# A change to a kernel

A Trainium2 kernel in raw Bass. Each change is traced through the code before it is run; then its result is given, and at the end why.

## The inputs

From the reference program:

~~~python
D_MODEL = 1024
BATCH = 1
SEQ = 512
DEPTH = 2
CHUNK = 64
N_MIXERS = 2
FOX_HEADS = 8
FOX_HEAD_DIM = D_MODEL // FOX_HEADS
Q_BLOCK = 128
RET_HEADS = 4
RET_QK_DIM = D_MODEL // RET_HEADS
RET_V_DIM = 2 * D_MODEL // RET_HEADS
D_FF = -(-8 * D_MODEL // (3 * 256)) * 256
ROPE_BASE = 10000.0
EPS = 1e-6
N_FOX_LAYERS = (DEPTH + 1) // 2
N_RET_LAYERS = DEPTH // 2
N_NSA_LAYERS = (DEPTH + N_MIXERS - 1) // N_MIXERS
N_DIFF_LAYERS = DEPTH // N_MIXERS
REL_BUCKETS = 32
REL_MAX_DIST = 128
N_BIAS_MAPS = 16
NSA_HEADS = 16
NSA_GROUPS = 4
NSA_HPG = NSA_HEADS // NSA_GROUPS
NSA_HEAD_DIM = D_MODEL // NSA_HEADS
NSA_WIDTH = NSA_HEADS * NSA_HEAD_DIM
NSA_KV = NSA_GROUPS * NSA_HEAD_DIM
CMP_BLOCK = 32
CMP_STRIDE = 16
CMP_HIDDEN = 2 * NSA_HEAD_DIM
SEL_BLOCK = 64
SEL_TOPK = 8
WINDOW = 512
NSA_QBLOCK = 64
NSA_SPLIT_SIZES = [NSA_WIDTH] + [NSA_KV] * 6 + [3 * NSA_HEADS, NSA_WIDTH]
NSA_IN = sum(NSA_SPLIT_SIZES)
DIFF_HEADS = 8
DIFF_HALF = D_MODEL // (2 * DIFF_HEADS)
def setup_inputs(seed=0):
    out = dict(first_inputs(seed))
    for name, value in second_inputs(seed + 1).items():
        if name != "x":
            out[name + "_2"] = value
    return out
def setup_inputs(seed=0):
    import zlib
    import numpy as np
    out = dict(_drawn_inputs(seed))
    spreads = {}
    factors = {}
    for name, (base, spread) in spreads.items():
        noise = np.random.default_rng([zlib.crc32(name.encode()), seed]).standard_normal(out[name].shape)
        drawn = base * np.exp(spread * noise) if base else spread * noise
        out[name] = __import__('jax').numpy.asarray(drawn.astype(out[name].dtype))
    for name, factor in factors.items():
        out[name] = (out[name] * factor).astype(out[name].dtype)
    return out
~~~

## The kernel

This version passes the check below. Parts that the changes do not touch are left out, as marked.

~~~python
import math
from contextlib import ExitStack
import numpy as np
import concourse.bass as bass
from concourse import mybir
F32 = mybir.dt.float32
F32R = mybir.dt.float32r
ACT = mybir.ActivationFunctionType
ALU = mybir.AluOpType
AX = mybir.AxisListType
S = 512
D = 1024
FF = 2816
EPS = 1e-6
NEG = -1e30
# ... lines 16 to 20 left out
def bucket(lag):
    if lag < 16:
        return lag
    return 15 + sum(lag >= b for b in BUCKET_STARTS)
def constants():
# ... lines 26 to 32 left out
    for j in range(1024):
# ... lines 34 to 36 left out
        else:
            onehot[32, j] = NEG
# ... lines 39 to 52 left out
def weight_chunks():
    chunks = []
    def block8(name, *cols):
        nk = 1024 // sum(n for _, n in cols)
# ... lines 57 to 120 left out
    def up(self, name, *keys, step=1):
        v = self.count.get(name, 0) + step
        self.count[name] = v
        for key in keys:
            self.value[name, key] = v
        self.newest[name.split("_")[0]] = (name, v)
        return self.sem(name), step
    def at(self, name, key):
        if self.counting:
            return self.sem(name), 0
        return self.sem(name), self.value[name, key]
# ... lines 132 to 143 left out
        self.do, self.met = engine, {}
# ... lines 145 to 147 left out
    def wait_ge(self, sem, value):
        if value and self.met.get(id(sem), 0) < value:
            self.met[id(sem)] = value
            self.do.wait_ge(sem, value)
# ... lines 152 to 159 left out
def memory(nc, ctx, I, C, out, scratch, kept):
    M = Memory()
    M.I, M.C, M.scratch = I, C, scratch
# ... lines 163 to 178 left out
    M.X = sb(ctx, "x", [128, 4, D])
# ... lines 180 to 206 left out
    with ExitStack() as stack:
        M.ffn = [ffn()]
        M.norm["n2"] = norm_rows(stack)
        b = M.bias = Memory()
# ... lines 211 to 225 left out
    with ExitStack() as hold:
        a = M.nsa = Memory()
        a.Q0 = sb(hold, "qn", [128, 8, S], F32R)
        with ExitStack() as stack:
# ... lines 230 to 245 left out
            a.sc, a.scs = [sb(stack, "sc", [128, 4, 32]) for _ in range(2)], [sb(stack, "scs", [128, 4, 4]) for _ in range(2)]
# ... lines 247 to 267 left out
def chunk_views(M, n):
    _, _, nk, cols = CHUNKS[n]
    width = sum(k for _, k in cols)
# ... lines 271 to 279 left out
def cmp_blocks(i):
    return 7 + 8 * i
def lag_bias(buf, row, first, n):
    return bass.AP(tensor=buf[:, :].tensor, offset=first, ap=[[row, 128], [-1, n]])
def turned(norm):
# ... lines 285 to 289 left out
def sp_program(sp, T, M):
    at, up = T.at, T.up
    def load_x(t):
        sp.do.dma_start(M.X[:, t, :], M.x_rows[:, t, :]).then_inc(*up(f"x{t}", "x", step=16))
    def load_weights(n):
        name, r0, nk, cols = CHUNKS[n]
        width = sum(k for _, k in cols)
# ... lines 297 to 315 left out
    for t in range(4):
        sp.wait_ge(*at("dve_x", ("post1", t)))
        sp.do.dma_start(M.out_rows[:, t, :], M.X[:, t, :]).then_inc(*up("out", t, step=16))
# ... lines 319 to 327 left out
    at, up, I = T.at, T.up, M.I
# ... lines 329 to 344 left out
def pool_fox(pool, T, M):
    at, up, f = T.at, T.up, M.fox
# ... lines 347 to 349 left out
    for h in range(8):
# ... lines 351 to 355 left out
        for r in (64, 96):
            pool.do.tensor_scalar(f.Lc[j][r:r + 8, :], M.ident[r:r + 8, r + h:r + h + 1].to_broadcast([8, S]),
                                  -1.0, None, ALU.mult).then_inc(*up("pool_lr", h))
    T.note("pool", "fox attention")
    T.note("pool", "fox")
def pool_bias(pool, T, M):
    at, up, b = T.at, T.up, M.bias
    pool.wait_ge(*at("pool_gain", "n2"))
    pool.do.memset(b.tab[32:33, :], 1.0).then_inc(*up("pool_one", "tab"))
    pool.do.dma_start(b.tab[0:32, :], M.I["rel_bias_table_2"]).then_inc(*up("ldtab", "tab", step=16))
    pool.do.dma_start(b.oh[:, :], M.C["c_bucket"]).then_inc(*up("ldoh", "oh", step=16))
    pool.wait_ge(*at("dve_rv", 1))
    pool.do.dma_start(M.scratch, b.rv[:, :]).then_inc(*up("ldscr", "scratch", step=16))
    T.note("pool", "ffn0")
def pool_ret(pool, T, M):
    at, up, r = T.at, T.up, M.ret
    stage_begins(pool, T, "ffn0")
    pool.wait_ge(*at("ldscr", "scratch"))
    pool.do.dma_start(r.DT[:, :, :], M.C["c_decay"]).then_inc(*up("lddt", "decay", step=16))
    for n, name in enumerate(("c_cos", "c_sin")):
        pool.do.dma_start(r.cs[:, n, :], M.C[name]).then_inc(*up("ldcs", "turns", step=16))
    c = 0
    for half in range(2):
        for w in range(2):
            for f in (0, 2):
                n, tb = half * 4 + f, r.tmp[c % 2]
                pool.wait_ge(*at("dve_rope", (w, n + 1, "sin")))
                pool.do.tensor_tensor(r.qk[w][:, n, :], r.qk[w][:, n, :], tb[:, 1, :], ALU.subtract).then_inc(*up("pool_rope", (w, n)))
                pool.wait_ge(*at("dve_rope", (w, n + 1, "cos")))
                pool.do.tensor_tensor(r.qk[w][:, n + 1, :], r.qk[w][:, n + 1, :], tb[:, 0, :], ALU.add).then_inc(
                    *up("pool_rope", (w, n + 1), ("pair", c)))
                c += 1
    T.note("pool", "ret attention")
    T.note("pool", "ret gates")
    T.note("pool", "ret")
def pool_nsa(pool, T, M):
    at, up, a, I = T.at, T.up, M.nsa, M.I
    T.note("pool", "ffn1")
    T.note("pool", "nsa heads")
    stage_begins(pool, T, "ffn1")
    pool.do.dma_start(a.any[:, :], M.C["c_any"]).then_inc(*up("ldany", "any", step=16))
    pool.do.dma_start(M.kept, M.X[:, :, :]).then_inc(*up("stx", "kept", step=16))
    def load_bt(h):
        src = bass.AP(tensor=M.scratch.tensor, offset=M.scratch.offset + h * 1024 + 384, ap=[[1, 128], [1, 512]])
        pool.wait_ge(*at("ldscr", "scratch"))
        if h >= 4:
            pool.wait_ge(*at("act_exp", ("nsa", h - 4, 1, 3)))
        pool.do.dma_start(a.BT[h % 4][:, :], src).then_inc(*up(f"bt{h % 4}", h, step=16))
    def load_w1(n):
        src = I[f"nsa_cmp_w1_{n}_2"][0].rearrange("(t p) n -> p t n", p=128)
        for c in range(2):
            pool.do.dma_start(M.xn[c][:, :].rearrange("p (t n) -> p t n", t=8), src[:, 8 * c:8 * c + 8, :]).then_inc(
                *up(f"ldw1{n}", "w1", step=16))
    for h in range(4):
        load_bt(h)
    for w in range(2):
        pool.do.memset(a.kvc[w][64:128, 0:4, 511:512], 0.0).then_inc(*up("pool_pad", (w, 0)))
        pool.wait_ge(*at("pool_pad", (w, 0)))
        pool.do.memset(a.kvc[w][:, 4, :], 0.0).then_inc(*up("pool_pad", (w, 1)))
        pool.wait_ge(*at("pool_pad", (w, 1)))
    for w, n in enumerate("kv"):
        pool.do.dma_start(a.per[:, w, :], I[f"nsa_cmp_pe_{n}_2"][0]).then_inc(*up("ldpe", "pe", step=16))
    for w, n in enumerate("kv"):
        for c in range(2):
            pool.do.dma_start(a.w2[:, w, c * 64:c * 64 + 64], I[f"nsa_cmp_w2_{n}_2"][0]).then_inc(*up("ldw2", "w2", step=16))
    pool.wait_ge(*at("stx", "kept"))
    pool.do.memset(a.vcmp[:, :, :, :], 0.0).then_inc(*up("pool_pad", "values"))
    pool.wait_ge(*at("pe_turned", ("n4", 2, 1)))
    pool.wait_ge(*at("pe_turned", ("n4", 3, 1)))
    load_w1("k")
    pool.wait_ge(*at("pe_cmp", ("hidden", 0)))
    load_w1("v")
    def weigh(n):
        h, br, i = nsa_tile(n)
        buf, cell = a.rows[n % 8][:, 0:128 * (i + 1)], M.smalls[:, n % CELLS, 2:3]
        pool.wait_ge(*at("dve_gate", "any"))
        pool.wait_ge(*at("dve_recip", ("nsa", n)))
        pool.do.tensor_scalar(buf, buf, cell, a.gate[:, i, 3 * h + 1 + br:3 * h + 2 + br], ALU.mult, ALU.mult).then_inc(
            *up("pool_weigh", n))
    def scores(n):
        h = n // 8
        x, y = a.sc[h % 2], a.scs[h % 2]
# ... lines 438 to 443 stand in the diff
            pool.do.tensor_tensor(y[:, :, 2], y[:, :, 2], a.gate[:, :, 3 * h], ALU.mult).then_inc(*up("pool_cmp", (h, "gate")))
# ... lines 445 to 456 stand in the diff
        if 0 <= n - 1 < 128:
            weigh(n - 1)
        if 0 <= n - 10 < 128:
            after(n - 10)
    T.note("pool", "nsa attention")
def pool_residual(pool, T, M):
    stage_begins(pool, T, "nsa attention")
    for t in range(4):
        pool.do.dma_start(M.X[:, t, :], M.kept[:, t, :]).then_inc(*T.up(f"ldx{t}", "back", step=16))
def pool_diff(pool, T, M):
    at, up, d, I = T.at, T.up, M.diff, M.I
    T.note("pool", "nsa")
    stage_begins(pool, T, "nsa")
    for n, m in enumerate(("q1", "k1", "q2", "k2")):
        pool.do.dma_start(d.lq[:, n, :], I[f"diff_lambda_{m}_2"][0].partition_broadcast(128)).then_inc(*up("ldlq", "lq", step=16))
    pool.do.dma_start(d.subr[:, :], I["diff_subln_2"][0].rearrange("(t p) -> t p", p=128)).then_inc(*up("ldsub", "row", step=16))
    def load_bt(h):
        for m in range(2):
            k = 2 * h + m
            src = bass.AP(tensor=M.scratch.tensor, offset=M.scratch.offset + k * 1024 + 384, ap=[[1, 128], [1, 512]])
            if h >= 2:
                pool.wait_ge(*at("act_exp", ("diff", 4 * (h - 2) + 3, m)))
            pool.do.dma_start(d.BT[k % 4][:, :], src).then_inc(*up(f"btd{k % 4}", k, step=16))
    def weigh(n):
        i = n % 4
        b0, r0 = d.rows[n % 6][:, 0:128 * (i + 1)], M.smalls[:, 2 * n % CELLS, 2:3]
        r1 = M.smalls[:, (2 * n + 1) % CELLS, 2:3]
        if i < 3:
            pool.wait_ge(*at("dve_recip", ("diff", n, 0)))
            pool.do.tensor_scalar(b0, b0, r0, None, ALU.mult).then_inc(*up("pool_weigh", ("diff", n, 0)))
        pool.wait_ge(*at("dve_recip", ("diff", n, 1)))
        pool.wait_ge(*at("dve_lam", "lambda"))
        pool.do.tensor_scalar(r1, r1, d.lam[:, 4:5], None, ALU.mult).then_inc(*up("pool_weigh", ("diff", n, 1)))
    for n in range(32 + 1):
        if n == 0:
            load_bt(0)
        if n < 32 and n % 4 == 1 and n // 4 + 1 < 8:
            load_bt(n // 4 + 1)
        if n >= 1:
            weigh(n - 1)
    T.note("pool", "diff")
def halves(M):
    return lambda k: (M.HTh[:, k, :], M.HTl[:, k, :])
def pe_bank(pe, T, b):
    for name, key in pe.free[b]:
        pe.wait_ge(*T.at(name, key))
def pe_weights(pe, T, n):
    pe.wait_ge(*T.at("act_hi", n))
    pe.wait_ge(*T.at("dve_lo", n))
def pe_product(pe, T, M, tag, mode, rows, operand, ready, width, freed, late=None):
    banks = T.bank[tag] = pe.banks4()
    n_out = max(1, width // 128) if mode == "F" else 4
    if late:
        pe_late(pe, T, M, late)
    k0 = 0
    while k0 < rows:
        n = pe.use
        pe.use += 1
        wh, wl, nk = chunk_views(M, n)
        first, last = k0 == 0, k0 + nk == rows
        for o in range(n_out):
            b = banks[o]
            if first:
                pe_bank(pe, T, b)
            pe_weights(pe, T, n)
            for k in range(nk):
                for name, key in ready(k0 + k, None if mode == "F" else o):
                    pe.wait_ge(*T.at(name, key))
                h, l = operand(k0 + k)
                if mode == "F":
                    f1 = min(width, o * 128 + 128)
                    x, y = wh[:, k, o * 128:f1], wl[:, k, o * 128:f1]
                    dst, parts = M.bank[b][0:f1 - o * 128, :], [(x, h), (x, l), (y, h)]
                else:
                    dst, cols = M.bank[b][:, 0:width], slice(o * 128, o * 128 + 128)
                    parts = [(h[:, cols], wh[:, k, :]), (h[:, cols], wl[:, k, :]), (l[:, cols], wh[:, k, :])]
                for q, (x, y) in enumerate(parts):
                    stop = last and k == nk - 1 and q == 2
                    done = k == nk - 1 and q == 2 and o == n_out - 1
                    i = pe.do.matmul(dst, x, y, start=first and k == 0 and q == 0, stop=stop)
# ... lines 537 to 637 left out
def pe_fox(pe, T, M):
    at, up, f, h_ = T.at, T.up, M.fox, halves(M)
    ready = turned("n0")
# ... lines 641 to 698 left out
def pe_ffn(pe, T, M, i, late, closes):
    at, up, f, ready, h_ = T.at, T.up, M.ffn[i], turned(late[0]), halves(M)
# ... lines 701 to 719 left out
    for g in range(1, 6):
        gate(g)
        if g == 1 and i == 0:
            for half in range(2):
                b = T.bank["bias", half] = pe.banks4()[3]
# ... lines 725 to 728 left out
                pe.do.matmul(M.bank[b][0:16, :], M.bias.tab[:, :], M.bias.oh[:, half * 512:half * 512 + 512],
# ... lines 730 to 734 left out
def pe_ret(pe, T, M):
    at, up, r, h_ = T.at, T.up, M.ret, halves(M)
    ready = turned("n2")
# ... lines 738 to 805 left out
def pe_nsa(pe, T, M):
    at, up, a, h_ = T.at, T.up, M.nsa, halves(M)
    ready = turned("n4")
# ... lines 809 to 815 left out
    i.then_inc(*up("pe_cmp", "positions"))
    pe.free[b] = [("dve_pe", 1)]
    pe_product(pe, T, M, "nsa sw", "F", 8, h_, ready, 512, lambda o: [("act_k", o), ("dve_k", o)])
    def hidden(w):
        b = T.bank["nsa hidden", w] = pe.banks4()[0]
# ... lines 821 to 831 left out
        i.then_inc(*up("pe_cmp", ("hidden", w)))
        pe.free[b] = [("act_hid", w)]
    hidden(0)
    pe_product(pe, T, M, "nsa gate", "F", 8, h_, ready, 48, dve_frees("act_gate", "nsa gate"))
    pe_product(pe, T, M, "nsa z0", "F", 8, h_, ready, 512, dve_frees("act_z", "nsa z0"))
    hidden(1)
# ... lines 838 to 842 left out
    i.then_inc(*up("pe_cmp", "gates"))
# ... lines 844 to 849 left out
    pe.do.matmul(M.bank[b][:, 0:124], a.w2[:, 0, :], a.hid[:, 0, :], start=True, stop=True).then_inc(*up("pe_cmp", "keys"))
# ... lines 851 to 856 left out
    i.then_inc(*up("pe_cmp", "values"))
# ... lines 858 to 863 left out
    def cmp_scores(h):
# ... lines 865 to 871 left out
        t.then_inc(*up("pe_cmp", ("scores", h)))
        pe.free[3] = [("dve_cmp", (h, "max"))]
# ... lines 874 to 886 left out
    def turn(n):
# ... lines 888 to 895 left out
        if n % 8 == 1:
            h = n // 8
            pe_bank(pe, T, 3)
            pe.wait_ge(*at("pool_cmp", (h, "weighed")))
            pe.do.transpose(M.bank[3][:, 0:128], a.sc[h % 2][:, :, :].rearrange("p i c -> p (i c)"), M.ident[:, :]).then_inc(
                *up("pe_cmp", ("turned", h)))
# ... lines 902 to 948 left out
def pe_diff(pe, T, M):
    at, up, d, h_ = T.at, T.up, M.diff, halves(M)
    ready = turned("n5")
# ... lines 952 to 965 left out
        (tag, mode), o, c = DIFF_FILL[u // 16], u % 16 // 4, u % 4
# ... lines 967 to 1076 left out
def act_split(act, T, M):
# ... lines 1078 to 1082 left out
    m = nk * sum(k for _, k in cols)
# ... lines 1084 to 1110 left out
def act_squares(act, T, M, norm, t, half, src, name, key):
# ... lines 1112 to 1115 left out
    act.do.activation(junk[:, :], src, ACT.Square, scale=1 / 32, accum_out=cells[:, t, half:half + 1]).then_inc(
# ... lines 1117 to 1128 left out
def act_program(act, T, M):
    gain = M.norm["n0"][0]
    act.wait_ge(*T.at("ldn0", "gain"))
    act.do.activation(gain[:, :], gain[:, :], ACT.Copy, scale=-0.5).then_inc(*T.up("act_gain", "n0"))
    for t in range(4):
        for half in range(2):
            act_squares(act, T, M, "n0", t, half, M.X[:, t, half * 512:half * 512 + 512], f"x{t}", "x")
# ... lines 1136 to 1147 left out
def act_add_and_root(act, T, M, norm, tag, half):
    def take(o):
        act_squares(act, T, M, norm, o, half, M.X[:, o, half * 512:half * 512 + 512], "dve_x", (tag, o))
# ... lines 1151 to 1161 left out
def act_fox(act, T, M):
    at, up, f = T.at, T.up, M.fox
    act_by_tile(act, T, M, late=("n0", {1: (2,), 2: (3,)}))
    def take_f(o):
# ... lines 1166 to 1169 left out
        act.do.activation(u, u, ACT.Exp, scale=-1.0).then_inc(*up("act_f", "exp"))
        act.wait_ge(*at("act_f", "exp"))
        act.do.activation(u, u, ACT.Ln, bias=1.0).then_inc(*up("act_f", "ln"))
    def take_q(base):
        def take(o):
            stage_begins(act, T, "n0")
            act.wait_ge(*at("pe_product", (f"fox q{base}", o)))
            act.do.activation(f.qT[:, base + o, :], M.bank[T.bank[f"fox q{base}"][o]][:, :], ACT.Copy, scale=128 ** -0.5).then_inc(
# ... lines 1178 to 1186 left out
    def exp(n):
# ... lines 1188 to 1190 left out
        act.do.activation(buf, buf, ACT.Exp, bias=mx, scale=-1.0, accum_out=sm).then_inc(*up("act_exp", ("fox", n)))
# ... lines 1192 to 1216 left out
    at, up, f = T.at, T.up, M.ffn[i]
# ... lines 1218 to 1255 left out
def act_final(act, T, M, half):
    def take(o):
        act_squares(act, T, M, "fin", o, half, M.X[:, o, half * 512:half * 512 + 512], "dve_x", (f"down15 {half}", o))
# ... lines 1259 to 1262 left out
def act_between(act, T, M, post, norm, o):
# ... lines 1264 to 1271 left out
    for half in range(2):
        act_squares(act, T, M, norm, o, half, M.X[:, o, half * 512:half * 512 + 512], "dve_x", (post, o))
    if o == 3:
        act_root(act, T, M, norm, 3)
def act_ret(act, T, M):
    at, up, r = T.at, T.up, M.ret
# ... lines 1278 to 1291 left out
    for h in range(4):
        for i in (3, 2, 1, 0):
# ... lines 1294 to 1298 left out
            act.do.activation(r.V[:, i, h * 512:h * 512 + 512], M.bank[4 + i][:, :], ACT.Identity, bias=r.cell[:, 4, m:m + 1],
                              scale=r.cell[:, 3, m:m + 1]).then_inc(*up("act_y", (h, i)))
# ... lines 1301 to 1321 left out
    turn(0)
    for g in range(4):
        if g < 3:
            turn(g + 1)
            act_product(act, T, M, 2)
            act_product(act, T, M, 2)
    stage_begins(act, T, "ret gates")
    a, b = (act_add_and_root(act, T, M, "n3", f"ret out3 {half}", half) for half in range(2))
    def both(o):
        a(o)
        b(o)
    act_by_tile(act, T, M, both)
    T.note("act", "ret")
def act_nsa(act, T, M):
    at, up, a = T.at, T.up, M.nsa
    bank = T.bank
    act_by_tile(act, T, M, late=("n4", {1: (2,), 2: (3,)}))
    def take_c(o):
        stage_begins(act, T, "ffn1")
        act.wait_ge(*at("pe_product", ("nsa c", o)))
        for g2 in range(2):
            act.do.activation(a.kvc[o // 2][0:64, 2 * (o % 2) + g2, :], M.bank[bank["nsa c"][o]][64 * g2:64 * g2 + 64, :], ACT.Copy).then_inc(
                *up("act_kvc", o))
    def take_sw(o):
        dst = a.k[o // 2]
        act.wait_ge(*at("pe_product", ("nsa sw", o)))
        for g2 in range(2):
            own = slice(64 * g2, 64 * g2 + 64)
            act.do.activation(dst[own, 2 * (o % 2) + g2, :], M.bank[bank["nsa sw"][o]][own, :], ACT.Copy).then_inc(
                *up("act_k", (o, g2), o))
    def take_z(base):
        def take(o):
            act.wait_ge(*at("pe_product", (f"nsa z{base}", o)))
            if base:
                act.wait_ge(*at("dve_pe", 1))
                act.wait_ge(*at("pe_cmp", "values"))
                act.wait_ge(*at("pe_cmp", "gates"))
            act.do.activation(a.Z[:, base + o, :], M.bank[bank[f"nsa z{base}"][o]][:, :], ACT.Silu).then_inc(*up("act_z", (f"nsa z{base}", o)))
        return take
    def take_gate(o):
        act.wait_ge(*at("pe_product", ("nsa gate", 0)))
        act.do.activation(a.gtf, M.bank[bank["nsa gate"][0]][0:48, :], ACT.Sigmoid).then_inc(*up("act_gate", ("nsa gate", 0)))
    def hidden(w):
        act.wait_ge(*at("pe_cmp", ("hidden", w)))
        act.wait_ge(*at("dve_pev", w))
        act.do.activation(a.hid[:, w, :], M.bank[bank["nsa hidden", w]][:, 0:124], ACT.Silu, bias=a.pev[:, w:w + 1]).then_inc(*up("act_hid", w))
    def take_q(base):
        def take(o):
            t, b = base + o, o % 2
            r = 64 * (t // 2 % 2)
            hi = M.xn[0][:, b * S:b * S + S]
            act.wait_ge(*at("pe_product", (f"nsa q{base}", o)))
            act.wait_ge(*at("pe_cmp", ("hidden", 1)))
            if t >= 2:
                act.wait_ge(*at("act_q", t - 2))
                act.wait_ge(*at("dve_q", t - 2))
                act.wait_ge(*at("dve_qlo", t - 2))
            act.do.activation(hi.bitcast(F32R), M.bank[bank[f"nsa q{base}"][o]][:, :], ACT.Copy, scale=0.125).then_inc(*up("act_qhi", t))
            act.wait_ge(*at("act_qhi", t))
            for par in range(2):
                act.do.activation(query(M, 2 * t + par)[r:r + 64, :], hi[64 * par:64 * par + 64, :], ACT.Copy).then_inc(*up("act_q", t))
        return take
    act_product(act, T, M, 4, 4, take_c)
    act_product(act, T, M, 4, 4, take_sw)
    hidden(0)
    act_product(act, T, M, 1, 1, take_gate)
    act_product(act, T, M, 4, 4, take_z(0))
    hidden(1)
    act.wait_ge(*at("pe_cmp", "keys"))
    act.do.activation(a.kcmp[:, :, 0:31], M.bank[bank["nsa keys"]][:, 0:124].rearrange("p (g c) -> p g c", g=4), ACT.Copy).then_inc(
        *up("act_kcmp", "hi"))
    act_product(act, T, M, 4, 4, take_z(4))
    act_product(act, T, M, 4, 4, take_q(0))
    act_product(act, T, M, 4, 4, take_q(4))
    T.note("act", "nsa heads")
    stage_begins(act, T, "nsa heads")
    def exp(n):
        h, br, i = nsa_tile(n)
        buf, mx, sm = a.rows[n % 8][:, 0:128 * (i + 1)], M.smalls[:, n % CELLS, 0:1], M.smalls[:, n % CELLS, 1:2]
        act.wait_ge(*at("dve_max", ("nsa", n)))
# ... lines 1402 to 1411 stand in the diff
            act.wait_ge(*at("pe_pt", ("nsa", n)))
            if n >= 6:
                act.wait_ge(*at("pe_pv", ("nsa", n - 6)))
            act.do.activation(a.pT[n % 6][:, 0:i + 1, :], M.bank[4 + n % 2][:, 0:128 * (i + 1)].rearrange("p (k c) -> p k c", k=i + 1),
                              ACT.Copy).then_inc(*up("act_pt", ("nsa", n)))
        if n % 8 == 1:
            h = n // 8
            act.wait_ge(*at("pe_cmp", ("turned", h)))
            if h >= 2:
                act.wait_ge(*at("pe_pv", ("nsa head", h - 2)))
            act.do.activation(a.pcT[h % 2][:, :], M.bank[3][:, 0:128], ACT.Copy).then_inc(*up("act_pc", h))
    def after(n):
        if n % 16 == 15:
            t = n // 16
            act.wait_ge(*at("dve_o", t))
            act.do.activation(attended(M, t)[0], a.prod[:, :], ACT.Copy).then_inc(*up("act_o", t))
    for n in range(128 + 10):
        if n < 128:
            exp(n)
        if 0 <= n - 6 < 128:
            turned_out(n - 6)
        if 0 <= n - 10 < 128:
            after(n - 10)
    T.note("act", "nsa attention")
    stage_begins(act, T, "nsa attention")
    def take_post(half):
        banks = T.bank[f"post0 {half}"]
        def take(o):
            act_squares(act, T, M, "post0", o, half, M.bank[banks[o]][:, :], "pe_product", (f"post0 {half}", o))
            if half:
                act_between(act, T, M, "post0", "n5", o)
        return take
    act_product(act, T, M, 4, 4, take_post(0))
    act_by_tile(act, T, M, take_post(1))
    T.note("act", "nsa")
def act_diff(act, T, M):
    at, up, d = T.at, T.up, M.diff
    bank = T.bank
    act_by_tile(act, T, M, late=("n5", {1: (2,), 2: (3,)}))
    stage_begins(act, T, "nsa")
    act.wait_ge(*at("dve_lam", "dots"))
    act.do.activation(d.lam[:, 2:4], d.lam[:, 0:2], ACT.Exp).then_inc(*up("act_lam", "exp"))
    def take_z(tag, o):
        act.wait_ge(*at("pe_product", (tag, o)))
        act.do.activation(d.Z[:, int(tag[-1]) + o, :], M.bank[bank[tag][o]][:, :], ACT.Copy).then_inc(*up("act_z", (tag, o)))
    def take_q(tag, o):
        act.wait_ge(*at("pe_product", (tag, o)))
        act.do.activation(d.qT[:, int(tag[-1]) + o, :], M.bank[bank[tag][o]][:, :], ACT.Copy, scale=0.125).then_inc(
            *up("act_out", (tag, o)))
    def fill(u):
        (tag, _), o, c = DIFF_FILL[u // 16], u % 16 // 4, u % 4
        if c == 3 and tag[5] == "q":
            take_q(tag, o)
        if c == 3 and tag[5] == "z":
            take_z(tag, o)
        if o == 3 and tag != DIFF_FILL[-1][0]:
            act_split(act, T, M)
    act_product(act, T, M, 4, 4, lambda o: take_q("diff q0", o))
    act_product(act, T, M, 4)
    T.note("act", "diff heads")
    def exp(n):
        i = n % 4
        for m in range(2):
            row, c = (d.rows[n % 6], d.seconds[n % 3])[m], (2 * n + m) % CELLS
            buf = row[:, 0:128 * (i + 1)]
            act.wait_ge(*at("dve_max", ("diff", n, m)))
            act.do.activation(buf, buf, ACT.Exp, bias=M.smalls[:, c, 0:1], scale=-1.0, accum_out=M.smalls[:, c, 1:2]).then_inc(
                *up("act_exp", ("diff", n, m)))
    def turned_out(n):
        i = n % 4
        act.wait_ge(*at("pe_pt", ("diff", n)))
        if n >= 3:
            act.wait_ge(*at("pe_pv", ("diff", n - 3)))
        act.do.activation(d.pT[n % 3][:, 0:i + 1, :], M.bank[4][:, 0:128 * (i + 1)].rearrange("p (k c) -> p k c", k=i + 1),
                          ACT.Copy).then_inc(*up("act_pt", ("diff", n)))
    def after(n):
        h, i = n // 4, n % 4
        if i == 3:
            ov, sq = M.bank[5][:, :].rearrange("p (i n) -> p i n", i=4), d.sqb[:, :].rearrange("p (i n) -> p i n", i=4)
            act.wait_ge(*at("pe_pv", ("diff", n)))
# ... lines 1492 to 1545 left out
def dve_split(dve, T, M):
# ... lines 1547 to 1551 left out
    m = nk * sum(k for _, k in cols)
    wh, wl = M.hl[n % HL_SLOTS]
    dve.wait_ge(*T.at("act_hi", n))
    dve.do.tensor_tensor(wl[:, 0:m], M.raw[n % RAW_SLOTS][:, 0:m], wh[:, 0:m].bitcast(F32), ALU.subtract).then_inc(*T.up("dve_lo", n))
# ... lines 1556 to 1578 left out
def dve_root(dve, T, M, norm, t):
# ... lines 1580 to 1583 left out
    dve.do.scalar_tensor_tensor(out=v, in0=m0, scalar=EPS, in1=m1, op0=ALU.add, op1=ALU.add).then_inc(*T.up("dve_cell", (norm, t, "v")))
# ... lines 1585 to 1587 left out
    dve.do.scalar_tensor_tensor(out=n, in0=r, scalar=r, in1=v, op0=ALU.mult, op1=ALU.mult).then_inc(*T.up("dve_cell", (norm, t, "n")))
    dve.wait_ge(*T.at("dve_cell", (norm, t, "n")))
    dve.do.scalar_tensor_tensor(out=o, in0=n, scalar=3.0, in1=r, op0=ALU.subtract, op1=ALU.mult).then_inc(*T.up("dve_cell", (norm, t, "o")))
    dve.wait_ge(*T.at("dve_cell", (norm, t, "o")))
    return o
def dve_scale(dve, T, M, norm, t, gained):
# ... lines 1594 to 1602 left out
    dve.do.scalar_tensor_tensor(out=M.xn[t % 2][:, :], in0=M.X[:, t, :], scalar=o, in1=M.norm[norm][0][:, :], op0=ALU.mult,
                                op1=ALU.mult).then_inc(*T.up("dve_xn", (norm, t)))
def dve_turn(dve, T, M, norm, t):
    ts = slice(t * 128, t * 128 + 128)
    for half in range(2):
# ... lines 1608 to 1610 left out
        dve.do.tensor_tensor(M.HTl[:, ks, ts], pv, M.HTh[:, ks, ts].bitcast(F32), ALU.subtract).then_inc(
# ... lines 1612 to 1619 left out
def dve_add(dve, T, M, tag, half):
    def take(o):
        xs = M.X[:, o, half * 512:half * 512 + 512]
        dve.wait_ge(*T.at("pe_product", (tag, o)))
        dve_x_newest(dve, T, o)
        dve.do.tensor_tensor(xs, xs, M.bank[T.bank[tag][o]][:, :], ALU.add).then_inc(*T.up("dve_x", (tag, o)))
        dve.x[o] = (tag, o)
    return take
def dve_add_and_scale(dve, T, M, norm, tag, half):
    add = dve_add(dve, T, M, tag, half)
    def take(o):
        add(o)
# ... lines 1632 to 1656 left out
def dve_fox(dve, T, M):
    at, up, f = T.at, T.up, M.fox
# ... lines 1659 to 1671 left out
    def take_f(o):
        dve.wait_ge(*at("pe_product", ("fox f", 0)))
        dve.wait_ge(*at("ldbf", "bf"))
        dve.do.tensor_scalar(z, M.bank[T.bank["fox f"][0]][0:8, :], f.bf[:, 0:1], None, ALU.add).then_inc(*up("dve_f", ("fox f", 0)))
        dve.wait_ge(*at("act_f", "ln"))
        dve.do.scalar_tensor_tensor(out=lg, in0=z, scalar=0.0, in1=u, op0=ALU.min, op1=ALU.subtract).then_inc(*up("dve_f", "log"))
# ... lines 1678 to 1680 left out
        dve.do.tensor_tensor_scan(c, z, lg, 0.0, ALU.mult, ALU.add).then_inc(*up("dve_f", "sum"))
# ... lines 1682 to 1684 left out
    dve.wait_ge(*at("dve_f", "sum"))
    dve.do.tensor_copy(f.chi[:, :], c).then_inc(*up("dve_f", "high"))
    for j in range(2):
        for buf in (f.Lc[j], f.Rc[j]):
            dve.do.memset(buf[:, :].bitcast(F32), 0.0).then_inc(*up("dve_lr", "nought"))
    for j in range(2):
        for buf, r in ((f.Lc[j], 0), (f.Rc[j], 64)):
            dve.wait_ge(*at("dve_lr", "nought"))
# ... lines 1693 to 1695 left out
            dve.do.tensor_tensor(buf[r + 32:r + 40, :], c, f.chi[:, :].bitcast(F32), ALU.subtract).then_inc(*up("dve_lr", "rows"))
# ... lines 1697 to 1699 left out
    def prepare(h):
# ... lines 1701 to 1704 left out
        for r in (0, 32):
            dve.do.tensor_copy(f.Rc[h % 2][r:r + 8, :], M.ident[r:r + 8, r + h:r + h + 1].to_broadcast([8, S])).then_inc(*up("dve_lr", h))
# ... lines 1707 to 1709 left out
    def largest(n):
# ... lines 1711 to 1723 left out
        dve.do.tensor_tensor_reduce(f.rows[n % 6][:, 0:L], M.bank[n % 4][:, 0:L], f.causal[:, 384 - 128 * i:512], -1.0, BIG,
                                    ALU.add, ALU.min, M.smalls[:, n % CELLS, 0:1]).then_inc(*up("dve_max", ("fox", n)))
# ... lines 1726 to 1731 left out
    def after(n):
        h, i = n // 4, n % 4
        if i == 3:
            dve.wait_ge(*at("act_ht", ("fox o", h)))
            dve.do.tensor_tensor(M.HTl[:, h, :], M.bank[6 + h % 2][:, :], M.HTh[:, h, :].bitcast(F32), ALU.subtract).then_inc(
# ... lines 1737 to 1748 left out
def dve_ffn(dve, T, M, i, late):
    at, up, f = T.at, T.up, M.ffn[i]
    def take_up(g):
        def take(o):
# ... lines 1753 to 1761 left out
            dve.do.tensor_tensor(f.al[g % 2][:, o, :], f.pr[:, o, :], f.ah[g % 2][:, o, :].bitcast(F32), ALU.subtract).then_inc(
# ... lines 1763 to 1769 left out
    for g in range(1, 6):
        dve_product(dve, T, M, 4)
        dve_product(dve, T, M, 4, 4, take_up(g))
        if g == 1 and i == 0:
            stage_begins(dve, T, "fox")
            for half in range(2):
                dve.wait_ge(*at("pe_bias", half))
                dve.do.tensor_copy(M.bias.rv[:, half * 512:half * 512 + 512], M.bank[T.bank["bias", half]][0:16, :]).then_inc(*up("dve_rv", half))
# ... lines 1778 to 1781 left out
    else:
        a, add = (dve_add(dve, T, M, f"down15 {half}", half) for half in range(2))
        def b(o):
            add(o)
# ... lines 1786 to 1802 left out
def dve_whole(dve, T, M, post, o):
# ... lines 1804 to 1806 left out
    if post == "fin":
        dve.do.scalar_tensor_tensor(out=M.X[:, o, :], in0=M.X[:, o, :], scalar=r, in1=M.norm["fin"][0][:, :], op0=ALU.mult,
                                    op1=ALU.mult).then_inc(*T.up("dve_x", (post, o)))
    else:
        for half in range(2):
            dve.wait_ge(*T.at("dve_y", (post, o, half)))
        dve.do.scalar_tensor_tensor(out=M.X[:, o, :], in0=M.Y[int(post[-1])][:, o, :], scalar=r, in1=M.X[:, o, :], op0=ALU.mult,
                                    op1=ALU.add).then_inc(*T.up("dve_x", (post, o)))
# ... lines 1815 to 1821 left out
def dve_ret(dve, T, M):
    at, up, r = T.at, T.up, M.ret
# ... lines 1824 to 1858 left out
    def normalise(h, i):
# ... lines 1860 to 1867 left out
        dve.do.tensor_scalar(v, var, 1.0, EPS, ALU.mult, ALU.add).then_inc(*up("dve_ycell", (h, i, "v")))
# ... lines 1869 to 1873 left out
        dve.do.scalar_tensor_tensor(out=a, in0=a, scalar=-0.5, in1=v, op0=ALU.mult, op1=ALU.mult).then_inc(*up("dve_ycell", (key, "half")))
        dve.wait_ge(*at("dve_ycell", (key, "half")))
        dve.do.scalar_tensor_tensor(out=o, in0=a, scalar=1.5, in1=y, op0=ALU.add, op1=ALU.mult).then_inc(*up("dve_ycell", (key, "o")))
        dve.wait_ge(*at("dve_ycell", (key, "o")))
        dve.do.scalar_tensor_tensor(out=nm, in0=mean, scalar=-1.0, in1=o, op0=ALU.mult, op1=ALU.mult).then_inc(*up("dve_ycell", (h, i, "shift")))
# ... lines 1879 to 1895 left out
    def turn(g):
        ks = slice(g % 2 * 4, g % 2 * 4 + 4)
        for t in range(4):
# ... lines 1899 to 1901 left out
            dve.do.tensor_tensor(M.HTl[:, ks, ts], pv, M.HTh[:, ks, ts].bitcast(F32), ALU.subtract).then_inc(*up("dve_ht", ("ret", g, t)))
# ... lines 1903 to 1914 left out
def dve_nsa(dve, T, M):
    at, up, a, bank = T.at, T.up, M.nsa, T.bank
# ... lines 1917 to 1925 left out
    def take_sw(o):
        w = o // 2
        dst, ps = a.k[w], M.bank[bank["nsa sw"][o]]
        for g2 in range(2):
# ... lines 1930 to 1932 left out
            dve.do.tensor_tensor(a.kl[w][own, g, :], ps[own, :], dst[own, g, :].bitcast(F32), ALU.subtract).then_inc(*up("dve_k", (o, g2)))
            dve.do.tensor_copy(dst[other, g, :], dst[own, g, :].bitcast(F32)).then_inc(*up("dve_k", o))
            dve.wait_ge(*at("dve_k", (o, g2)))
            dve.do.tensor_copy(a.kl[w][other, g, :], a.kl[w][own, g, :].bitcast(F32)).then_inc(*up("dve_k", o))
    def pev(w):
        dve.wait_ge(*at("pe_cmp", ("hidden", w)))
        dve.do.tensor_copy(a.pev[:, w:w + 1], M.bank[bank["nsa hidden", w]][:, 124:125]).then_inc(*up("dve_pev", w))
    def take_q(base):
        def take(o):
            t, b = base + o, o % 2
            r = 64 * (t // 2 % 2)
            hi, lo = (x[:, b * S:b * S + S] for x in M.xn)
            dve.wait_ge(*at("act_qhi", t))
            if t >= 2:
                dve.wait_ge(*at("dve_q", t - 2))
            dve.do.scalar_tensor_tensor(out=lo, in0=M.bank[bank[f"nsa q{base}"][o]][:, :], scalar=0.125, in1=hi, op0=ALU.mult,
                                        op1=ALU.subtract).then_inc(*up("dve_qlo", t))
            dve.wait_ge(*at("dve_qlo", t))
            for par in range(2):
                dve.do.tensor_copy(query(M, 2 * t + par)[64 - r:128 - r, :], lo[64 * par:64 * par + 64, :]).then_inc(*up("dve_q", t))
        return take
    dve_by_tile(dve, T, M, take_v, late=("n4", {1: (2,), 2: (3,)}))
    dve_product(dve, T, M, 4, 4, take_c)
    dve.wait_ge(*at("pe_cmp", "positions"))
    dve.wait_ge(*at("pool_pad", (1, 1)))
    for w in range(2):
        src = M.bank[bank["nsa positions"]][0:64, w * 32:w * 32 + 32]
        dve.do.tensor_copy(a.kvc[w][0:64, 4, 0:32], src).then_inc(*up("dve_pe", w))
        dve.do.tensor_copy(a.kvc[w][64:128, 4, 0:31], src[:, 1:32]).then_inc(*up("dve_pe", w))
    dve_product(dve, T, M, 4, 4, take_sw)
    pev(0)
    dve_product(dve, T, M, 1)
    dve_product(dve, T, M, 4)
    pev(1)
    dve.wait_ge(*at("pe_cmp", "gates"))
    dve.do.tensor_copy(a.gate[:, :, :], M.bank[bank["nsa gates"]][:, 0:192].rearrange("p (t n) -> p t n", t=4)).then_inc(*up("dve_gate", "copy"))
    dve.wait_ge(*at("dve_gate", "copy"))
    dve.wait_ge(*at("ldany", "any"))
    dve.do.tensor_tensor(a.gate[:, :, 0:48:3], a.gate[:, :, 0:48:3], a.any[:, :].unsqueeze(2).to_broadcast([128, 4, 16]),
                         ALU.mult).then_inc(*up("dve_gate", "any"))
    for x in (a.kcmp, a.kcml):
        dve.do.memset(x[:, :, 31:32].bitcast(F32), 0.0).then_inc(*up("dve_kcmp", "nought"))
    dve.wait_ge(*at("act_kcmp", "hi"))
    dve.do.tensor_tensor(a.kcml[:, :, 0:31], M.bank[bank["nsa keys"]][:, 0:124].rearrange("p (g c) -> p g c", g=4),
                         a.kcmp[:, :, 0:31].bitcast(F32), ALU.subtract).then_inc(*up("dve_kcmp", "lo"))
    dve.wait_ge(*at("pe_cmp", "values"))
    dve.wait_ge(*at("pool_pad", "values"))
    for k in range(4):
        dve.do.tensor_copy(a.vcmp[32 * k:32 * k + 31, k, :, :], M.bank[bank["nsa values"]][0:31, 0:256].rearrange("p (g n) -> p g n", g=4)).then_inc(
            *up("dve_vcmp", "values"))
    dve_product(dve, T, M, 4)
    dve_product(dve, T, M, 4, 4, take_q(0))
    dve_product(dve, T, M, 4, 4, take_q(4))
    T.note("dve", "nsa heads")
    stage_begins(dve, T, "nsa heads")
    for x in a.sc:
        dve.do.memset(x[:, :, :], 0.0).then_inc(*up("dve_cmp", "nought"))
    def largest(n):
        h, br, i = nsa_tile(n)
        L = 128 * (i + 1)
        dve.wait_ge(*at(f"bt{h % 4}", h))
        dve.wait_ge(*at("pe_score", ("nsa", n)))
        if n >= 8:
            dve.wait_ge(*at("pe_pt", ("nsa", n - 8)))
        if n >= CELLS:
            dve.wait_ge(*at("pool_weigh", n - CELLS))
        dve.do.tensor_tensor_reduce(a.rows[n % 8][:, 0:L], M.bank[n % 3][:, 0:L], lag_bias(a.BT[h % 4], 512, 127 + 128 * i, L),
                                    -1.0, BIG, ALU.add, ALU.min, M.smalls[:, n % CELLS, 0:1]).then_inc(*up("dve_max", ("nsa", n)))
        if n % 8 == 2:
            h = n // 8
            dve.wait_ge(*at("dve_cmp", "nought"))
            dve.wait_ge(*at("pe_cmp", ("scores", h)))
            dve.wait_ge(*at(f"bt{h % 4}", h))
            if h >= 2:
                dve.wait_ge(*at("pe_cmp", ("turned", h - 2)))
            for i in range(4):
                k, c = cmp_blocks(i), i * 128 + h // 4 * 32
                bias = bass.AP(tensor=a.BT[h % 4][:, :].tensor, offset=96 + 128 * i, ap=[[512, 128], [-16, k]])
                dve.do.tensor_tensor_reduce(a.sc[h % 2][:, i, 0:k], M.bank[3][:, c:c + k], bias, -1.0, BIG, ALU.add, ALU.min,
                                            a.scs[h % 2][:, i, 0:1]).then_inc(*up("dve_cmp", (h, "max")))
# ... lines 2013 to 2018 stand in the diff
        dve.do.reciprocal(M.smalls[:, n % CELLS, 2:3], M.smalls[:, n % CELLS, 1:2]).then_inc(*up("dve_recip", ("nsa", n)))
    def turned_out(n):
        _, _, i = nsa_tile(n)
        if nsa_dve(n):
            dve.wait_ge(*at("pe_pt", ("nsa", n)))
            if n >= 6:
                dve.wait_ge(*at("pe_pv", ("nsa", n - 6)))
            dve.do.tensor_copy(a.pT[n % 6][:, 0:i + 1, :], M.bank[4 + n % 2][:, 0:128 * (i + 1)].rearrange("p (k c) -> p k c", k=i + 1)).then_inc(
                *up("dve_pt", ("nsa", n)))
    def after(n):
        if n % 16 == 15:
            t = n // 16
            dve.wait_ge(*at("pe_pv", ("nsa head", 2 * t + 1)))
            dve.wait_ge(*at("act_z", (f"nsa z{t // 4 * 4}", t % 4)))
            if t:
                dve.wait_ge(*at("pool_o", t - 1))
            dve.do.tensor_tensor(a.prod[:, :], M.bank[6 + t % 2][:, :], a.Z[:, t, :], ALU.mult).then_inc(*up("dve_o", t))
    for n in range(128 + 10):
        if n < 128:
            largest(n)
        if 0 <= n - 1 < 128:
            total(n - 1)
        if 0 <= n - 6 < 128:
            turned_out(n - 6)
        if 0 <= n - 10 < 128:
            after(n - 10)
    T.note("dve", "nsa attention")
    dve.x = ["back"] * 4
    stage_begins(dve, T, "nsa attention")
    def first(o):
        dve_post(dve, T, M, "post0", 0, o)
    def second(o):
        dve_post(dve, T, M, "post0", 1, o)
        dve_between(dve, T, M, "post0", "n5", o)
    dve_product(dve, T, M, 4, 4, first)
    dve_by_tile(dve, T, M, second)
    T.note("dve", "nsa")
def dve_diff(dve, T, M):
    at, up, d, bank = T.at, T.up, M.diff, T.bank
    def take_v(tag, o):
        half = int(tag[-1])
        stage_begins(dve, T, "nsa")
        dve.wait_ge(*at("pe_product", (tag, o)))
        dve.do.tensor_copy(d.V[:, o, half * 512:half * 512 + 512], M.bank[bank[tag][o]][:, :]).then_inc(*up("dve_out", (tag, o)))
    def take_k(tag, o):
        dve.wait_ge(*at("pe_product", (tag, o)))
        dve.do.tensor_copy(d.kT[:, int(tag[-1]) + o, :], M.bank[bank[tag][o]][:, :]).then_inc(*up("dve_out", (tag, o)))
    def fill(u):
        (tag, _), o, c = DIFF_FILL[u // 16], u % 16 // 4, u % 4
        if c == 3 and tag[5] == "k":
            take_k(tag, o)
        if c == 3 and tag[5] == "v":
            take_v(tag, o)
        if o == 3 and tag != DIFF_FILL[-1][0]:
            dve_split(dve, T, M)
    dve_by_tile(dve, T, M, lambda o: take_v("diff v0", o), late=("n5", {1: (2,), 2: (3,)}))
    dve.wait_ge(*at("ldlq", "lq"))
    for m in range(2):
        dve.do.tensor_tensor_reduce(d.lq[:, 2 * m, :], d.lq[:, 2 * m, :], d.lq[:, 2 * m + 1, :], 1.0, 0.0, ALU.mult, ALU.add,
                                    d.lam[:, m:m + 1]).then_inc(*up("dve_lam", "dots"))
    dve.wait_ge(*at("act_lam", "exp"))
    dve.do.tensor_tensor(d.lam[:, 5:6], d.lam[:, 3:4], d.lam[:, 2:3], ALU.subtract).then_inc(*up("dve_lam", "less"))
    dve.wait_ge(*at("dve_lam", "less"))
    dve.do.tensor_scalar(d.lam[:, 4:5], d.lam[:, 5:6], -LAMBDA_INIT, None, ALU.add).then_inc(*up("dve_lam", "lambda"))
    dve.wait_ge(*at("pe_turned", "subln"))
    dve.do.tensor_scalar(d.subl[:, :], M.bank[bank["diff subln"]][:, 0:8], 1.0 - LAMBDA_INIT, None, ALU.mult).then_inc(*up("dve_sub", "subln"))
    dve_product(dve, T, M, 4)
    dve_product(dve, T, M, 4, 4, lambda o: take_k("diff k0", o))
    T.note("dve", "diff heads")
    def largest(n):
        h, i = n // 4, n % 4
        L = 128 * (i + 1)
        for m in range(2):
            c, k = (2 * n + m) % CELLS, 2 * h + m
            dve.wait_ge(*at("pe_score", ("diff", n, m)))
            dve.wait_ge(*at(f"btd{k % 4}", k))
            if m == 0 and n >= 6:
                dve.wait_ge(*at("pe_pt", ("diff", n - 6)))
            elif m == 0:
                for t in (2, 3):
# ... lines 2099 to 2103 left out
            dve.do.tensor_tensor_reduce((d.rows[n % 6], d.seconds[n % 3])[m][:, 0:L], M.bank[(2 * n + m) % 4][:, 0:L],
                                        lag_bias(d.BT[k % 4], 512, 127 + 128 * i, L), -1.0, BIG, ALU.add, ALU.min,
# ... lines 2106 to 2116 left out
    def join(n):
# ... lines 2118 to 2122 left out
        dve.do.scalar_tensor_tensor(out=b0, in0=b1, scalar=r1, in1=b0, op0=ALU.mult, op1=ALU.add).then_inc(*up("dve_join", n))
    def after(n):
        h, i = n // 4, n % 4
        if i == 3:
            dve.wait_ge(*at("act_sq", h))
            dve.do.tensor_reduce(d.oss[:, h, :], d.sqb[:, :].rearrange("p (i n) -> p i n", i=4), AX.X, ALU.add).then_inc(*up("dve_oss", h))
    def mean(part):
# ... lines 2130 to 2132 left out
        dve.do.tensor_scalar(v, d.oss[:, rows, :].rearrange("p a b -> p (a b)"), 1.0 / 128, EPS, ALU.mult, ALU.add).then_inc(
            *up("dve_ocell", ("v", part)))
    def newton(part):
# ... lines 2136 to 2141 left out
        dve.do.scalar_tensor_tensor(out=a, in0=a, scalar=-0.5, in1=v, op0=ALU.mult, op1=ALU.mult).then_inc(*up("dve_ocell", ("half", part)))
        dve.wait_ge(*at("dve_ocell", ("half", part)))
        dve.do.scalar_tensor_tensor(out=o, in0=a, scalar=1.5, in1=y, op0=ALU.add, op1=ALU.mult).then_inc(*up("dve_ocell", ("o", part)))
        dve.wait_ge(*at("dve_ocell", ("o", part)))
    def scale_o(h):
        ov = d.qT[:, h, :].rearrange("p (i n) -> p i n", i=4)
        dve.wait_ge(*at("act_od", h))
        dve.do.tensor_tensor(ov, ov, d.ocell[:, 3, 4 * h:4 * h + 4].unsqueeze(2).to_broadcast([128, 4, 128]), ALU.mult).then_inc(
# ... lines 2150 to 2154 left out
        dve.do.scalar_tensor_tensor(out=d.pr[k], in0=M.bank[k % 4][:, :], scalar=d.subl[:, k:k + 1], in1=d.Z[:, k, :], op0=ALU.mult,
                                    op1=ALU.mult).then_inc(*up("dve_pr", k))
    def low(k):
        dve.wait_ge(*at("act_ht", ("diff o", k)))
        dve.do.tensor_tensor(M.HTl[:, k, :], d.pr[k], M.HTh[:, k, :].bitcast(F32), ALU.subtract).then_inc(*up("dve_ht", ("diff o", k)))
# ... lines 2160 to 2221 left out
    arrays, I, C = {}, {}, {}
# ... lines 2223 to 2225 left out
        I[name] = nc.dram_tensor(f"in_{name}", a.shape, mybir.dt.from_np(a.dtype), kind="ExternalInput").ap()
# ... lines 2227 to 2235 left out
~~~

## The check

Each version is built for the chip and then run in the instruction-level simulator with its race detector on. The run must end, and the outputs must be finite and agree with the reference within bounds. A version can fail by a data race, a semaphore race, a deadlock, NaN or inf, wrong values, a read of memory that it has not written, or a refusal by the build. The simulator fills memory that was never written with NaN and refuses most reads of bytes that still belong to an earlier tile. The race detector takes semaphore waits and drains, with what follows from them, as order. Queue order serves between TensorE's matmuls and transposes, except in the row-tile case below; on another engine it does not order a compute instruction's write after an earlier compute instruction's read, whatever the distance. It also counts as data races, when nothing orders them, two engines on one PSUM bank and 32-partition quadrant, reads included; two matmuls from different row tiles of one tiling mode into one bank and quadrant; and two Pool instructions in which different Q7 cores both read or both write the same 16 partitions, the cores being counted from each operand's start partition. A wait on an engine's compute instruction covers its earlier compute instructions. Most reads of SBUF or PSUM bytes last written under another tensor's name are refused, padding included.

## Change 1, to the kernel above

~~~diff
--- before.py
+++ after.py
@@ -438,6 +438,11 @@
         if n % 16 == 3 and 2 <= h < 14:
             load_bt(h + 2)
             load_bt(h + 3)
+        if n % 8 == 2:
+            pool.wait_ge(*at("dve_cmp", (h, "max")))
+            pool.wait_ge(*at("pool_cmp", (h, "hidden")))
+            pool.do.tensor_tensor(x[:, :, 0:31], y[:, :, 0:1].to_broadcast([128, 4, 31]), x[:, :, 0:31], ALU.subtract).then_inc(
+                *up("pool_cmp", (h, "less")))
         if n % 8 == 4:
             pool.wait_ge(*at("dve_gate", "any"))
             pool.wait_ge(*at("dve_cmp", (h, "recip")))
@@ -445,12 +450,22 @@
             pool.wait_ge(*at("pool_cmp", (h, "gate")))
             pool.do.tensor_tensor(x[:, :, 0:31], x[:, :, 0:31], y[:, :, 2:3].to_broadcast([128, 4, 31]), ALU.mult).then_inc(
                 *up("pool_cmp", (h, "weighed")))
+        if n % 8 == 5 and 1 <= h < 15:
+            hide(h + 1)
+    def hide(h):
+        for i in range(3):
+            pool.wait_ge(*at("dve_cmp", "nought"))
+            if h >= 2:
+                pool.wait_ge(*at("pe_cmp", ("turned", h - 2)))
+            pool.do.memset(a.sc[h % 2][:, i, cmp_blocks(i):31], -NEG).then_inc(*up("pool_cmp", (h, "hidden")))
     def after(n):
         if n % 16 == 15:
             t = n // 16
             oh, ol = attended(M, t)
             pool.wait_ge(*at("act_o", t))
             pool.do.tensor_tensor(ol, a.prod[:, :], oh.bitcast(F32), ALU.subtract).then_inc(*up("pool_o", t))
+    for h in range(2):
+        hide(h)
     for n in range(128 + 10):
         if n < 128:
             scores(n)
@@ -1402,10 +1417,9 @@
         act.do.activation(buf, buf, ACT.Exp, bias=mx, scale=-1.0, accum_out=sm).then_inc(*up("act_exp", ("nsa", n), ("nsa", h, br, i)))
         if n % 8 == 2:
             h = n // 8
-            act.wait_ge(*at("dve_cmp", (h, "max")))
-            for i in range(4):
-                x, y = a.sc[h % 2][:, i, 0:cmp_blocks(i)], a.scs[h % 2][:, i, :]
-                act.do.activation(x, x, ACT.Exp, bias=y[:, 0:1], scale=-1.0, accum_out=y[:, 1:2]).then_inc(*up("act_cmp", h))
+            x = a.sc[h % 2][:, :, 0:31]
+            act.wait_ge(*at("pool_cmp", (h, "less")))
+            act.do.activation(x, x, ACT.Exp).then_inc(*up("act_cmp", h))
     def turned_out(n):
         _, _, i = nsa_tile(n)
         if not nsa_dve(n):
@@ -2013,6 +2027,8 @@
         if n % 8 == 4:
             y = a.scs[n // 8 % 2]
             dve.wait_ge(*at("act_cmp", n // 8))
+            dve.do.tensor_reduce(y[:, :, 1], a.sc[n // 8 % 2][:, :, 0:31], AX.X, ALU.add).then_inc(*up("dve_cmp", (n // 8, "sum")))
+            dve.wait_ge(*at("dve_cmp", (n // 8, "sum")))
             dve.do.reciprocal(y[:, :, 2], y[:, :, 1]).then_inc(*up("dve_cmp", (n // 8, "recip")))
     def total(n):
         dve.wait_ge(*at("act_exp", ("nsa", n)))
~~~

### Trace

1. Hunks, in order.
 - Pool `scores`, `n % 8 == 2`: a subtract writes `x[:, :, 0:31]` in place from `y[:, :, 0:1]`, key `(h, "less")`.
 - Pool, `n % 8 == 5`: calls `hide(h + 1)`. `hide` memsets columns `cmp_blocks(i):31` of `a.sc[h % 2]` to 1e30. `hide(0)` and `hide(1)` come before the loop.
 - ACT: four Exp with bias and accumulator become one Exp over `x[:, :, 0:31]`, after `(h, "less")`.
 - DVE: a `tensor_reduce` into `y[:, :, 1]`, key `"sum"`, waited on before the reciprocal.

2. Shapes and coverage. `cmp_blocks` gives 7, 15, 23, 31. `hide` covers columns 7..30, 15..30 and 23..30 for i = 0, 1, 2. DVE's reduce writes 0:7, 0:15, 0:23 and 0:31. Together they fill 0:31 of all four rows without overlap. Column 31 keeps the DVE zero. Every byte of `sc` was first written by `dve.do.memset(x[:, :, :], 0.0)`, under that name. `y[:, :, 0]` comes from the four DVE reduces and `y[:, :, 1]` from the new one, before the reciprocal reads it.

3. Legality. The Pool operands are all SBUF, of shape [128, 4, 31], in the broadcast form the weighing already uses. The memset stays in SBUF. The DVE output `y[:, :, 1]` is [128, 4] against input [128, 4, 31], reduced over the free dim. All operands start at partition 0, so the warning about two DVE inputs in different quadrants does not apply, and Q7 cores keep their own 16 partitions.

4. Which heads get hidden? Before the loop 0 and 1; then for h = 1..14 at n = 8h + 5, heads 2..15 (n = 13 gives 2, n = 61 gives 8, n = 117 gives 15). All sixteen are covered, each before its `less` at 8h + 2. `hide` is defined before the loop first calls `scores`.

5. Is `hide` ordered against the DVE memset and stage reuse? `pool.wait_ge(*at("dve_cmp", "nought"))` waits for the last memset, itself after `stage_begins(dve, T, "nsa heads")`. That closes it for heads 0 and 1.

6. Can `hide(h)` overwrite what head h - 2 still uses? The wait is `pe_cmp ("turned", h - 2)`. The transpose waits for `pool_cmp (h, "weighed")`, which follows `recip`, then `sum`, `act_cmp` and `less`. So Pool's, ACT's, DVE's and PE's accesses for head h - 2 are all behind that one wait. The Trainium skill's GPSIMD page warns that consecutive Pool instructions are no barrier between cores; here the semaphores order them anyway.

7. The subtract at n = 2, 66, 122 waits for `(h, "max")`, the last of four DVE reduces, and for `(h, "hidden")`, the last of three memsets. Both producers of `x` and the producer of `y0` are covered. ACT then waits for `less`, DVE's sum for `act_cmp`, the reciprocal for `sum`, and Pool's weighing for `recip` and its own `gate`. The in-place chain is complete.

8. Does DVE rewrite `y0` or `y1` over an earlier read? For h >= 2, `largest` waits for `("turned", h - 2)` before writing `y0`; that wait covers Pool's `less(h - 2)` read and DVE's own earlier reciprocal read. The new write of `y1` comes later still, at 8h + 4. No reliance on DVE queue order is left: the page on VectorE says the DRAIN after every DVE op does not make a same-engine read-after-write safe, and the explicit `"sum"` wait supplies that order.

9. Deadlock? ACT at iteration 8h + 2 now needs Pool at 8h + 2. Before that Pool has finished `weigh(8h)`, which needs DVE's `total(8h)` at iteration 8h + 1 and `act_exp` of tile 8h, already issued. It has also finished `after(8h - 9)`: at Pool iteration 25, `after(15)` needs `act_o` from ACT iteration 25, one before the blocked iteration 26. ACT's need for `max` at 8h + 2 existed before, so the PE and DVE side adds no dependency. `largest(8h + 2)` needs `pool_weigh` of 8h + 2 - `CELLS`; the value is left out, but any value of 2 or more is behind `weigh(8h)`.

10. The other new Pool stall: `hide(h + 1)` at 8h + 5 needs `turned(h - 1)`, from `turn(8h - 7)`. That rests on `weighed(h - 1)`, issued by Pool at 8h - 4, nine iterations earlier. The PE loop's lag is left out; ACT evacuates that transpose in `turned_out(8h - 7)`, its iteration 8h - 1. That leaves no cycle through 8h + 5. The pre-loop `hide` waits only on DVE entering the stage, and Pool's `"nsa heads"` note is recorded near the top of `pool_nsa`, before the added memsets. Nothing in DVE's stage wait depends on them.

11. Semaphores. The new keys only shift counts on `pool_cmp` and `dve_cmp`, each incremented by its own engine; the stored values follow, as `at` reads `self.value[name, key]`. Nothing is cleared.

12. Values. The reduce makes x = -(score + bias) with y0 its minimum; the old Exp was exp(y0 - x), the new is exp of the same difference. A hidden column gives y0 - 1e30, whose Exp is 0, so the sum over 31 matches the old sum over k, and hidden columns stay 0 through weighing and transpose.

13. What of tokens with no visible block, rows p < 31 of i = 0? There every x is 1e30 through the masked bias, and y0 is 1e30. Could y0 - 1e30 be positive, making Exp infinite and inf times 0 NaN? The bias is `onehot[32, j] = NEG` times the row `b.tab[32:33, :]` of 1.0. That buffer is memset without the `bitcast(F32)` that F32R buffers get, so it reads as plain fp32; a product with 1.0 and zeros returns NEG itself. Adding a score to -1e30 is absorbed in fp32, and `-NEG` rounds to the same fp32. The difference is 0.

14. Those rows now sum to 31 rather than 7. Does that change an output? `a.gate[:, :, 0:48:3]` is multiplied by `a.any`, loaded from `c_any`, and the weighing takes `y2` times that gate. With the mask zero there, weights are zero whatever the sum. The contents of `c_any` are left out; its name and its use on exactly the compressed gate support this, and 1/31 stays finite. `BIG` is left out too, but y0 came from the same seed before.

15. Weighing. No unordered access, cycle, unwritten byte or illegal operand was found. The residual risk is the fully masked rows, where exact cancellation of 1e30 and the zero gate carry the result. The riskiest new access is the `hide` memset into a buffer recycled every two heads; `pool.wait_ge(*at("pe_cmp", ("turned", h - 2)))` closes it. The forecast is a pass.

Verdict before the run: it passes the check (chance of passing: 87 in 100).

### Result

The version passed the check. It also gave the right result on a Trainium2 chip.

## Why change 1 passed

A near version failed with a data race:

~~~text
RaceCondition: Single-core race (core 0)
READ(sc_113) without proper synchronization with prior op WRITE(sc_113) which is Pool instruction #79, but this READ is only synchronized with Pool instructions through #74.
Prior Instruction I-18696 :  PL Memset wait:S[s_dve_cmp]>=2 out=[dt.float32@sc_113_set+7:[[128, 128], [1, 24]]] mode=Const constant=1900671690  update:S[s_pool_cmp]++1
Current Instruction I-18706 :  PL TensorTensor wait:S[s_dve_cmp]>=6 out=[dt.float32@sc_113_set:[[128, 128], [32, 4], [1, 31]]] in=[dt.float32@scs_115_set:[[16, 128], [4, 4], [0, 31]], dt.float32@sc_113_set:[[128, 128], [32, 4], [1, 31]]] op=AluOpType.subtract  update:S[s_pool_cmp]++1
~~~

From that version to this one:

~~~diff
--- before.py
+++ after.py
@@ -441,4 +441,5 @@
         if n % 8 == 2:
             pool.wait_ge(*at("dve_cmp", (h, "max")))
+            pool.wait_ge(*at("pool_cmp", (h, "hidden")))
             pool.do.tensor_tensor(x[:, :, 0:31], y[:, :, 0:1].to_broadcast([128, 4, 31]), x[:, :, 0:31], ALU.subtract).then_inc(
                 *up("pool_cmp", (h, "less")))
~~~

The place most likely to break is Pool's own order on `a.sc`. `hide` memsets the masked columns to 1e30, and the subtract at `n % 8 == 2` then reads all of `x[:, :, 0:31]`. Both are Pool instructions, and at head 0 `dve_cmp (h, "max")` covers only DVE's columns. The line that keeps it right is `pool.wait_ge(*at("pool_cmp", (h, "hidden")))`, which waits for the last of the three memsets and so for the earlier ones.

The near version lacks exactly that line. Its message names the pair: Memset I-18696 on `sc_113_set+7`, 24 wide (columns 7 to 30, row 0), and TensorTensor I-18706, which reads `sc_113` after only `s_dve_cmp>=6`. That is 2 zeroing memsets plus 4 reduces, hence head 0. The read was synchronized with Pool only through #74; the memset is #79.

The deciding rule comes from the check's text and the message: waits and drains order a read after a write, and Pool's queue order does not. The Trainium skill gives the chip hazard for partitions that a different core wrote. Both operands here start at partition 0, so each core would read its own write; harm on a chip from the near version is unlikely, and not run. Reuse two heads later is held by `pe_cmp ("turned", h - 2)`.

The trace in hindsight. The forecast was right. Step 7 decided it: it names both producers of `x` and the wait on `(h, "hidden")`, the line whose absence raced in the near version. Step 6 adds reuse of the buffer.

Step 4's 13, 61 and 117 give heads 2, 8 and 15; step 10's gap from 8h - 4 to 8h + 5 is 9; step 14's sums of 31 and 7 hold.

Steps 9, 10, 13 and 14 rested partly on left-out lines: `CELLS`, the lag of the PE loop, `BIG` and `tab`'s dtype, and `c_any`. The pass, on the simulator and on a chip, settles that no deadlock arose and that the masked rows stayed finite and right for these inputs.

To carry over. When a change has Pool fill part of a buffer that a later Pool instruction reads, check for a wait on the fill's own semaphore. A wait on another engine's writes to the same buffer does not cover it, unless those writes were themselves ordered after the fill by waits.
